# A change to a kernel

A Trainium2 kernel in raw Bass. Each change is traced through the code before it is run; then its result is given, and at the end why.

## The inputs

From the reference program:

~~~python
D_MODEL = 2048
BATCH = 1
SEQ = 128
DEPTH = 2
DEC_BATCH = 1
DEC_SEQ = 256
PAST_LEN = 128
GRID_W = 64
N_MIXERS = 2
N_NA_LAYERS = (DEPTH + 1) // 2
N_DN_LAYERS = DEPTH // 2
EPS = 1e-6
Q_BLOCK = 128
NA_HEADS = 16
NA_HEAD_DIM = D_MODEL // NA_HEADS
NA_WIDTH = NA_HEADS * NA_HEAD_DIM
NA_IN = 4 * NA_WIDTH
WIN_R = 8
WIN_C = 16
DN_K_HEADS = 16
DN_V_HEADS = 32
DN_HEAD_DIM = 128
DN_KEY_WIDTH = DN_K_HEADS * DN_HEAD_DIM
DN_VAL_WIDTH = DN_V_HEADS * DN_HEAD_DIM
DN_CONV_WIDTH = 2 * DN_KEY_WIDTH + DN_VAL_WIDTH
DN_IN = DN_CONV_WIDTH + DN_VAL_WIDTH + 4 * DN_V_HEADS
DN_CONV = 5
DN_CHUNK = 64
kernel_name = "hybrid_natten_deltanet_diffusion_step"
_drawn_inputs = setup_inputs
def setup_inputs(seed: int = 0) -> dict:
    key = jax.random.key(seed)
    ks = jax.random.split(key, 24)
    f32 = jnp.float32
    def nrm(k, shape, s=1.0):
        return jax.random.normal(k, shape, f32) * s
    dt = jnp.exp(jax.random.uniform(ks[19], (N_DN_LAYERS, 2, DN_V_HEADS), f32,
                                    jnp.log(1e-3), jnp.log(1e-1)))
    return {
        "x_prompt": nrm(ks[0], (BATCH, SEQ, D_MODEL)),
        "x_sample": nrm(ks[1], (DEC_BATCH, DEC_SEQ, D_MODEL)),
        "cache_na_k": nrm(ks[2], (DEC_BATCH, N_NA_LAYERS, PAST_LEN, NA_HEADS, NA_HEAD_DIM)),
        "cache_na_v": nrm(ks[3], (DEC_BATCH, N_NA_LAYERS, PAST_LEN, NA_HEADS, NA_HEAD_DIM)),
        "state_dn": nrm(ks[4], (DEC_BATCH, N_DN_LAYERS, 2, DN_V_HEADS, DN_HEAD_DIM, DN_HEAD_DIM), 0.1),
        "c": nrm(ks[5], (DEC_BATCH, D_MODEL)),
        "c_ctx": nrm(ks[6], (D_MODEL,)),
        "norm_w": 1.0 + nrm(ks[7], (DEPTH, D_MODEL), 0.02),
        "ada_w": nrm(ks[8], (DEPTH, D_MODEL, 3 * D_MODEL), 0.5 * D_MODEL ** -0.5),
        "ada_b": nrm(ks[9], (DEPTH, 3 * D_MODEL), 0.02),
        "na_w_in": nrm(ks[10], (N_NA_LAYERS, D_MODEL, NA_IN), D_MODEL ** -0.5),
        "na_w_out": nrm(ks[11], (N_NA_LAYERS, NA_WIDTH, D_MODEL), NA_WIDTH ** -0.5),
        "na_rpb": nrm(ks[12], (N_NA_LAYERS, NA_HEADS, 2 * WIN_R - 1, 2 * WIN_C - 1), 0.1),
        "dn_w_in": nrm(ks[13], (N_DN_LAYERS, D_MODEL, DN_IN), D_MODEL ** -0.5),
        "dn_conv_w": nrm(ks[14], (N_DN_LAYERS, DN_CONV, DN_CONV_WIDTH), DN_CONV ** -0.5),
        "dn_a_log": jnp.log(jax.random.uniform(ks[15], (N_DN_LAYERS, 2, DN_V_HEADS), f32, 1.0, 16.0)),
        "dn_dt_bias": jnp.log(jnp.expm1(dt)),
        "dn_norm_w": 1.0 + nrm(ks[16], (N_DN_LAYERS, DN_HEAD_DIM), 0.02),
        "dn_w_out": nrm(ks[17], (N_DN_LAYERS, DN_VAL_WIDTH, D_MODEL), DN_VAL_WIDTH ** -0.5),
        "final_norm_w": 1.0 + nrm(ks[18], (D_MODEL,), 0.02),
    }
def setup_inputs(seed=0):
    import zlib
    import numpy as np
    out = dict(_drawn_inputs(seed))
    spreads = {}
    factors = {'cache_na_k': 3.45,
     'cache_na_v': 2.822,
     'na_rpb': 64.0,
     'dn_norm_w': 27.072,
     'final_norm_w': 7.833}
    for name, (base, spread) in spreads.items():
        noise = np.random.default_rng([zlib.crc32(name.encode()), seed]).standard_normal(out[name].shape)
        drawn = base * np.exp(spread * noise) if base else spread * noise
        out[name] = __import__('jax').numpy.asarray(drawn.astype(out[name].dtype))
    for name, factor in factors.items():
        out[name] = (out[name] * factor).astype(out[name].dtype)
    return out
~~~

## The kernel

This version passes the check below. Parts that the changes do not touch are left out, as marked.

~~~python
from contextlib import ExitStack
import concourse.bass as bass
import numpy as np
from concourse import mybir
F32 = mybir.dt.float32
F32R = mybir.dt.float32r
ACT = mybir.ActivationFunctionType
ALU = mybir.AluOpType
AX_X = mybir.AxisListType.X
P = 128
D_MODEL = 2048
KT = D_MODEL // P
CTX = 128
LAT = 256
T = CTX + LAT
CHUNKS = T // P
# ... lines 17 to 20 left out
DN_K_HEADS = 16
# ... lines 22 to 31 left out
CONV_OUT = PADDED - 2 * PAD
# ... lines 33 to 39 left out
CONSTS = ["ident", "ones", "le", "ge", "gt", "lt", "near", "grid"]
def shape_constants():
# ... lines 42 to 46 left out
    tables = {"ident": m == i, "ones": m >= 0, "le": m <= i, "ge": m >= i, "gt": m > i, "lt": m < i,
              "near": m // 16 == i // 16, "grid": grid}
# ... lines 49 to 74 left out
    for n, item in enumerate(items):
        want = (n + 1) * len(parts) // (len(items) + 1)
        plan += parts[used:want] + [item]
        used = want
    return plan + parts[used:]
def with_ada(halves):
    plan = []
    for k in halves:
        plan += plan_fill([], [k]) + [("ada", k)]
    return plan
NA_PLAN = (with_ada([0, 1, 2, 3, 4]) + [("scores",)] + with_ada([5, 6]) + [("values",)] + plan_fill([], [7])
           + [("turn_probs",), ("ada", 7), ("attend",)])
NEWTON = 3
INVERT = [["ct"], ["p2", "p2t"], ["p4", "p4t", "x1"], ["p8t", "x2"], ["x3"], ["xt0"]]
for _n in range(1, NEWTON + 1):
    INVERT += [[f"t{_n}"], [f"xn{_n}", f"xt{_n}"]]
INVERT += [["res"], ["xf"]]
READ_BY_SCALAR = {"p2", "p2t", "p4", "p4t", "p8t", "xt0"} | {f"x{a}{n}" for a in "nt" for n in range(1, NEWTON + 1)}
_last = [("invert", n) for n in range(5, len(INVERT) - 1)] + [("recall", "A"), ("invert", len(INVERT) - 1)]
_scan = [("apply", "0"), ("apply", "A"), ("state", "A"), ("state", "0"), ("recall", "B"), ("apply", "B"), ("out",)]
DN_PLAN = (plan_fill([("decay", 0), ("decay", 1), ("broad", 1), ("decay", 2), ("broad", 2)], [0, 1])
           + plan_fill([], [2, 3, 4]) + [("norms",)] + plan_fill([], [5]) + [("gram",)]
# ... lines 97 to 102 stand in the diff
        what, arg = item[0], item[1] if len(item) > 1 else None
        if what == "decay":
            made.append((f"decay{arg}", "act"))
        elif what == "broad":
            made.append((f"broad{arg}", "act"))
        elif what == "norms":
            made += [("ss0", "act"), ("ss1", "act")]
        elif what == "gram":
            made += [(f"gram{c}", "dve") for c in range(CHUNKS)]
        elif what == "values":
            made.append((f"values{arg}", "dve"))
        elif what == "invert":
            for c in range(CHUNKS):
                made += [(f"{p}_{c}", "act" if p in READ_BY_SCALAR else "dve") for p in INVERT[arg]]
        elif what in ("recall", "apply"):
            made.append((f"{what}{arg}", "act" if what == "apply" and arg == "B" else "dve"))
        elif what == "state":
            made.append((f"state{arg}", "act" if arg == "0" else "dve"))
        elif what == "out_norm":
            made += [("on0", "act"), ("on1", "act")]
    return made
PRODUCTS = dn_products()
PRODUCT_AT = {name: n for n, (name, _) in enumerate(PRODUCTS)}
RING, RING_AT = 4, 2
assert len(PRODUCTS) % RING == 0
SCAN = {"0": (0, 0), "A": (1, 2), "B": (2, 1)}
def emit(nc, known, dram):
    steps = Steps(known)
    done = steps.done
    with ExitStack() as ctx:
# ... lines 133 to 136 left out
        banks = [ctx.enter_context(nc.psum_tensor(f"bank{n}", [P, 512], F32)) for n in range(8)]
# ... lines 138 to 144 left out
        K = {n: consts[:, j, :] for j, n in enumerate(CONSTS)}
# ... lines 146 to 155 left out
        TAB = [P, CHUNKS, 2, DN_V_HEADS]
# ... lines 157 to 159 left out
        bg = sb("bg", [P, CHUNKS, P])
        beta_now = sb("beta_now", [P, CHUNKS, 2, 2])
        g_now = sb("g_now", [P, CHUNKS, 2, 2])
# ... lines 163 to 188 left out
        V = region.take("V", [P, CHUNKS, P])
        gate_na = region.take("gate_na", [P, T])
        cache_k1 = region.take("cache_k1", [P, P])
# ... lines 192 to 194 left out
        probsT = region.take("probsT", [P, CTX + CHUNKS * LAT])
# ... lines 196 to 199 left out
        for c in range(CHUNKS):
            for name in ("mtr", "d", "e", "f", "g", "x"):
                inv[name, c] = region.take(f"inv_{name}{c}", [P, 4, P], F32R)
        overlay = Region(f32r_at - scratch_at)
        vn = {s: overlay.take(f"v_new{s}", [P, 4, P]) for s in "0AB"}
        vs = {s: overlay.take(f"v_state{s}", [P, 4, P]) for s in "0A"}
# ... lines 206 to 213 left out
        for c in range(CHUNKS):
            for name in ("c", "mt"):
                inv[name, c] = region.take(f"inv_{name}{c}", [P, 4, P])
        R = {"A": inv["mt", 1], "B": inv["mt", 2]}
# ... lines 218 to 220 left out
        dn_v = region.take("dn_v", [P, CHUNKS, 2, P])
        k_nat = region.take("k_nat", [P, CHUNKS, P])
        gram = region.take("gram", [P, 2, 2, P])
        decay = [region.take(f"decay{c}", [P, 4, P]) for c in range(CHUNKS)]
        q_dec = [None] + [region.take(f"q_dec{c}", [P, 4, P]) for c in (1, 2)]
        S = region.take("S", [P, 4, P])
# ... lines 227 to 248 left out
        def raw_wait(eng, phase, turn, k):
            n, _, per, _, _, _ = pos[phase]
            eng.wait_ge(raw_full[(n + k) % RAW_SLOTS], 16 * ((n + k) // RAW_SLOTS + 1) + turn * (16 * per // RAW_SLOTS))
            return (n + k) % RAW_SLOTS
        def split_place(phase, turn, k):
            n, m, per, split, _, _ = pos[phase]
# ... lines 255 to 259 left out
        def split_hi(act, phase, turn, k):
            raw_n, mk = split_place(phase, turn, k)
            _, _, per, split, _, _ = pos[phase]
# ... lines 263 to 274 left out
        def multiply(pe, phase, turn, k, part, hi, lo):
            raw_n, mk = split_place(phase, turn, k)
            _, m, per, split, t, tiles = pos[phase]
            tile, half = k // 2, k % 2
            bank = banks[(t + tile) % 2]
# ... lines 280 to 284 left out
            for j in range(part * each, (part + 1) * each):
# ... lines 286 to 288 left out
                nc.tensor.matmul(bank[:, 0:T], w_hi[:, slot, w], hi[:, kt, :], start=kt == 0, stop=False)
                nc.tensor.matmul(bank[:, 0:T], w_hi[:, slot, w], lo[:, kt, :], start=False, stop=False)
                last = nc.tensor.matmul(bank[:, 0:T], w_lo[:, slot, w], hi[:, kt, :], start=False, stop=kt == KT - 1)
            if part == FILL - 1:
                last.then_inc(s["halves_done"], 1)
        def tile_done(eng, phase, turn, tile):
            _, m, _, split, t, _ = pos[phase]
            eng.wait_ge(s["halves_done"], m + 2 * tile + 2 + turn * split)
            return banks[(t + tile) % 2]
        def tile_read(eng, phase, turn, tile):
            _, _, _, _, t, tiles = pos[phase]
# ... lines 300 to 302 left out
        def half_used(eng, phase, turn, k):
            n, _, per, _, _, _ = pos[phase]
            eng.wait_ge(consumed[(n + k) % RAW_SLOTS], (n + k) // RAW_SLOTS + 2 + turn * (per // RAW_SLOTS))
        def barrier(eng, me, phase):
            names = [p for p, _ in PHASES]
# ... lines 308 to 313 left out
        def ring(name):
            return banks[RING_AT + PRODUCT_AT[name] % RING]
        def ring_free(name):
            n = PRODUCT_AT[name] - RING
            before, reader = PRODUCTS[n]
            return reader, "v_newB" if before == "applyB" else before, n < 0
        def wait_steps(eng, turn, *which):
            latest = {}
            for engine, name, *back in which:
                at = steps.count(engine, name) - (steps.per_turn(engine) if back and back[0] else 0)
                latest[engine] = max(at, latest.get(engine, 0))
            for engine, at in latest.items():
                eng.wait_ge(steps.sems[engine], at + turn * steps.per_turn(engine) if steps.known else CREDIT)
# ... lines 327 to 348 left out
        def _(sp):
# ... lines 350 to 359 left out
        def _(pe):
            pe.sem_inc(s["tensor_steps"], CREDIT)
            pe.sem_inc(ada_used, 2)
            def sum_squares(pe, phase, turn):
                for k in range(KT):
                    wait_steps(pe, turn, ("act", f"square{k}"))
                    mm = nc.tensor.matmul(banks[2][:, 0:T], K["ones"], squares[:, k % 2, :], start=k == 0,
                                          stop=k == KT - 1)
                    done("pe", f"squared{k}", mm)
            def start(pe, phase, turn):
                pe.wait_ge(s["small_in"], 16 * SMALL_LOADS)
                sum_squares(pe, phase, turn)
            def ada_half(bank, weights, k):
                tile, half = k // 2, k % 2
                for j in range(HALF_K):
                    kt = half * HALF_K + j
                    mm = nc.tensor.matmul(bank[:, 2 * tile:2 * tile + 2], weights[:, j * P:(j + 1) * P],
                                          cond[:, kt, :], start=kt == 0, stop=kt == KT - 1)
                return mm
            def ada(pe, phase, turn):
                for g in range(2):
                    wait_steps(pe, turn, ("dve", f"mods{g}", 1))
                    for k in range(8):
                        slot = raw_wait(pe, phase, turn, 8 * g + k)
                        ada_half(banks[4 + g], raw[:, slot, :], k).then_inc(consumed[slot], 1)
            def na(pe, phase, turn):
                for item in NA_PLAN:
                    if item[0] == "part":
# ... lines 388 to 397 stand in the diff
                            mm = nc.tensor.matmul(banks[3 + r][:, LAT:T], q, cache_k1[:], start=True, stop=True)
                            done("pe", f"scores{r + 1}", mm)
                    elif item[0] == "values":
                        tile_read(pe, phase, turn, 2)
                        wait_steps(pe, turn, ("act", "V", 1))
                        for c in range(CHUNKS):
                            mm = nc.tensor.transpose(banks[5][:, c * P:(c + 1) * P], vT[:, c * P:(c + 1) * P], K["ident"])
                        done("pe", "values", mm)
                    elif item[0] == "turn_probs":
                        wait_steps(pe, turn, ("pool", "probs2"), ("dve", "probsT0", 1))
                        nc.tensor.transpose(banks[6][:, 0:P], probs[:, 0:P], K["ident"])
                        def turned(bank, at, c):
                            for r in range(2):
                                src = probs[:, CTX + r * T + c * P:CTX + r * T + (c + 1) * P]
                                mm = nc.tensor.transpose(bank[:, at + r * P:at + (r + 1) * P], src, K["ident"])
                            return mm
                        done("pe", "probsT0", turned(banks[6], P, 0))
                        turned(banks[2], 0, 1)
                        done("pe", "probsT1", turned(banks[2], LAT, 2))
                    elif item[0] == "attend":
                        wait_steps(pe, turn, ("dve", "probsT1"), ("act", "V"), ("pool", "cache_v1"))
# ... lines 419 to 434 left out
            def ba(pe, phase, turn):
# ... lines 436 to 439 left out
                for c in range(CHUNKS):
                    mm = nc.tensor.transpose(banks[2][:, c * P:(c + 1) * P], bgT[:, c * P:(c + 1) * P], K["ident"])
                done("pe", "bg", mm)
                wait_steps(pe, turn, ("dve", "bg"))
                for n, masks in enumerate((("le", "ge"), ("gt", "lt"), ("ones", "ones"))):
                    for c in range(CHUNKS):
                        for d in range(2):
                            at = (c * 2 + d) * DN_V_HEADS
                            mm = nc.tensor.matmul(banks[3 + n][:, at:at + DN_V_HEADS], K[masks[d]],
                                                  bg[:, c, 64 + 32 * d:96 + 32 * d], start=True, stop=True)
                    done("pe", f"sums{n}", mm)
            def dn(pe, phase, turn):
                o_bank = [banks[6], banks[7]]
                for item in DN_PLAN:
# ... lines 454 to 456 left out
                    elif what == "decay":
                        wait_steps(pe, turn, ("pool", f"g_mask{arg}"), ring_free(f"decay{arg}"))
                        for d, mask in enumerate(("gt", "lt")):
                            mm = nc.tensor.matmul(ring(f"decay{arg}")[:, 2 * d * P:(2 * d + 2) * P], K[mask],
# ... lines 461 to 463 left out
                    elif what == "broad":
                        wait_steps(pe, turn, ring_free(f"broad{arg}"))
                        mm = nc.tensor.matmul(ring(f"broad{arg}")[:], K["ones"],
                                              g_mask[:].rearrange("p v i -> p (v i)"), start=True, stop=True)
                        done("pe", f"broad{arg}", mm)
                    elif what == "norms":
                        for n in range(2):
                            wait_steps(pe, turn, ("pool", f"square{n}"), ring_free(f"ss{n}"))
                            mm = nc.tensor.matmul(ring(f"ss{n}")[:, 0:T], K["ones"], qk_sq[:, n, :], start=True, stop=True)
                            done("pe", f"ss{n}", mm)
                    elif what == "gram":
                        for c in range(CHUNKS):
                            wait_steps(pe, turn, ring_free(f"gram{c}"), ("dve", "unit1"))
                            kT = dn_qk[:, 1, c * P:(c + 1) * P]
                            bank = ring(f"gram{c}")
                            nc.tensor.matmul(bank[:, 0:P], kT, kT, start=True, stop=True)
                            nc.tensor.matmul(bank[:, P:2 * P], kT, dn_qk[:, 0, c * P:(c + 1) * P], start=True, stop=True)
                            mm = nc.tensor.transpose(bank[:, 2 * P:3 * P], kT, K["ident"])
                            done("pe", f"gram{c}", mm)
                    elif what == "values":
                        wait_steps(pe, turn, ring_free(f"values{arg}"), ("act", f"conv{2 + arg}"))
                        for c in range(CHUNKS):
                            at = c * P + (PAD if c else 0)
                            mm = nc.tensor.transpose(ring(f"values{arg}")[:, c * P:(c + 1) * P],
                                                     conv[:, arg, at:at + P], K["ident"])
                        done("pe", f"values{arg}", mm)
                    elif what == "invert":
                        for c in range(CHUNKS):
                            invert(pe, turn, arg, c)
                    elif what == "recall":
                        if arg == "B":
                            wait_steps(pe, turn, ring_free("recallB"), ("dve", "stateA"))
                        else:
                            pe.wait_ge(s["state_in"], 16 * (turn + 1) + (16 * GROUP if phase == "dn1" else 0))
                            wait_steps(pe, turn, ring_free("recallA"))
                        for d in range(2):
                            c = SCAN[arg][d]
                            mm = nc.tensor.matmul(ring(f"recall{arg}")[:, 2 * d * P:(2 * d + 2) * P],
                                                  dn_qk[:, 1, c * P:(c + 1) * P],
                                                  S[:, 2 * d:2 * d + 2, :].rearrange("p v e -> p (v e)"),
# ... lines 504 to 515 stand in the diff
                            mm = nc.tensor.matmul(ring(f"apply{arg}")[:, u * P:(u + 1) * P], inv["c", c][:, u, :],
# ... lines 517 to 525 stand in the diff
                                                  vs[arg][:, 2 * d:2 * d + 2, :].rearrange("p v e -> p (v e)"),
                                                  start=True, stop=True)
                        done("pe", f"state{arg}", mm)
                        if arg == "0":
                            outputs(pe, turn, "0")
                    elif what == "out":
                        outputs(pe, turn, "B")
                    elif what == "out_norm":
                        for v in range(2):
                            wait_steps(pe, turn, ring_free(f"on{v}"), ("act", f"o_sq{v}"))
# ... lines 536 to 546 stand in the diff
                        c, u = SCAN[step][d], 2 * d + v
                        mm = nc.tensor.matmul(o[:, c * P:(c + 1) * P], vn[step][:, u, :], decay[c][:, u, :],
                                              start=step == "A" and d == 0, stop=False, skip_group_check=True)
                        if step != "0":
                            mm = nc.tensor.matmul(o[:, c * P:(c + 1) * P], S[:, u, :], q_dec[c][:, u, :],
                                                  start=False, stop=step == "B" and d == 1, skip_group_check=True)
# ... lines 553 to 611 stand in the diff
        def _(act):
            act.sem_inc(s["scalar_steps"], CREDIT)
            def squares_of_x(act, phase, turn):
                for k in range(KT):
                    if k >= 2:
                        wait_steps(act, turn, ("pe", f"squared{k - 2}"))
                    done("act", f"square{k}", nc.scalar.activation(squares[:, k % 2, :], x[:, k, :], ACT.Square))
                wait_steps(act, turn, ("pe", f"squared{KT - 1}"))
                done("act", "log", nc.scalar.activation(logs[:], banks[2][:, 0:T], ACT.Ln, bias=bias_eps[:, 0:1],
                                                        scale=1.0 / D_MODEL))
                wait_steps(act, turn, ("act", "log"))
                done("act", "rstd", nc.scalar.activation(rstd[:], logs[:], ACT.Exp, scale=-0.5))
            def start(act, phase, turn):
                small = [(consts[:], "consts"), (cond[:], "cond"), (ada_b[:], "ada_b"), (norm_w[:], "norm_w"),
                         (cache_k[:], "cache_k"), (cache_v[:], "cache_v"),
                         (conv_w[:], "conv_w"), (alog_dt[:, 0:2], "alog_dt"), (dn_norm_w[:], "dn_norm_w")]
                for dst, name in small:
                    act.dma_start(dst, dram[name]).then_inc(s["small_in"], 16)
                act.dma_start(x[:], dram["x"]).then_inc(s["small_in"], 16)
                for row in range(ROWS):
                    for keys in range(ROWS):
                        rel = bass.AP(dram["rpb"].tensor, (ROWS - 1 - row + keys) * GRID_W * BIAS_W + GRID_W - 1,
# ... lines 634 to 654 left out
            def na(act, phase, turn):
                for item in NA_PLAN:
                    if item[0] == "part" and item[2] == 0:
                        k = item[1]
                        split_hi(act, phase, turn, k + LOOKAHEAD)
                        if k == 2:
                            bank = tile_done(act, phase, turn, 0)
                            nc.scalar.activation(qk[:, 0, :], bank[:, 0:T], ACT.Copy, scale=SCALE).then_inc(s["evacuated"], 1)
                        elif k == 4:
                            bank = tile_done(act, phase, turn, 1)
                            wait_steps(act, turn, ("pool", "cache_k1"))
                            nc.scalar.activation(qk[:, 1, :], bank[:, 0:T], ACT.Copy).then_inc(s["evacuated"], 1)
                        elif k == 6:
                            bank = tile_done(act, phase, turn, 2)
                            wait_steps(act, turn, ("pool", "cache_v1"))
                            nc.scalar.activation(vT[:], bank[:, 0:T], ACT.Copy).then_inc(s["evacuated"], 1)
                    elif item[0] == "scores":
                        for r in range(3):
                            wait_steps(act, turn, ("dve", f"max{r}"))
                            wide = slice(0, CTX) if r == 0 else slice(0, T)
                            dst = probs[:, 0:CTX] if r == 0 else probs[:, CTX + (r - 1) * T:CTX + r * T]
                            if r == 0:
                                wait_steps(act, turn, ("pe", "probsT1", 1))
                            done("act", f"exp{r}", nc.scalar.activation(
                                dst, banks[2 + r][:, wide], ACT.Exp, bias=stats[:, 0, r:r + 1],
# ... lines 680 to 683 left out
                    elif item[0] == "turn_probs":
                        bank = tile_done(act, phase, turn, 3)
                        wait_steps(act, turn, ("dve", "y", 1))
                        nc.scalar.activation(gate_na[:], bank[:, 0:T], ACT.Silu).then_inc(s["evacuated"], 1)
# ... lines 688 to 694 left out
            def ba(act, phase, turn):
                for k in range(2):
                    split_hi(act, phase, turn, k + LOOKAHEAD)
                bank = tile_done(act, phase, turn, 0)
                done("act", "exp_b", nc.scalar.activation(bt[0:64, :], bank[0:64, 0:T], ACT.Exp, scale=-1.0))
                act.wait_ge(s["small_in"], 16 * SMALL_LOADS)
                nc.scalar.activation(bt2[64:128, :], bank[64:128, 0:T], ACT.Identity,
# ... lines 702 to 709 left out
                for n, dst in enumerate((neg_egc, beta_egl, egl)):
                    wait_steps(act, turn, ("pe", f"sums{n}"))
                    done("act", f"table{n}", nc.scalar.activation(dst[:].rearrange("p c d h -> p (c d h)"),
                                                                  banks[3 + n][:, 0:CHUNKS * 2 * DN_V_HEADS], ACT.Exp))
            def dn(act, phase, turn):
# ... lines 715 to 717 left out
                act.dma_start(S[:], dram["state"][bass.ds(head, 1)].rearrange("a p u e -> p (a u) e"))\
                    .then_inc(s["state_in"], 16)
                def copy(name, dst, src, *others):
                    wait_steps(act, turn, ("pe", name), *others)
                    done("act", name, nc.scalar.activation(dst, src, ACT.Copy))
                for item in DN_PLAN:
                    what, arg = item[0], item[1] if len(item) > 1 else None
                    if what == "part" and item[2] == 0:
                        split_hi(act, phase, turn, arg + LOOKAHEAD)
                        if arg in (2, 4, 6, 8):
                            j = arg // 2 - 1
                            bank = tile_done(act, phase, turn, j)
                            wait_steps(act, turn, ("dve", f"conv{(j + 2) % 4}", j < 2))
                            nc.scalar.activation(padded[:, j % 2, PAD:PAD + CTX], bank[:, 0:CTX], ACT.Copy)
                            nc.scalar.activation(padded[:, j % 2, LAT_AT:LAT_AT + LAT], bank[:, CTX:T], ACT.Copy)\
                                .then_inc(s["evacuated"], 1)
                    if what == "part" and item[2] == 2 and arg in (2, 4, 6, 8):
                        j = arg // 2 - 1
                        wait_steps(act, turn, ("dve", f"conv{j}"))
                        if j < 2:
                            wait_steps(act, turn, ("pe", "recallB", 1), ("pool", "q_dec2", 1))
# ... lines 739 to 743 left out
                    if what == "part" and item[2] == 1 and arg == 11:
                        bank = tile_done(act, phase, turn, 4)
                        nc.scalar.activation(y_row(2 * turn), bank[:, 0:T], ACT.Silu).then_inc(s["evacuated"], 1)
                    if what == "decay":
                        wait_steps(act, turn, ("pe", f"decay{arg}"), ("pe", "outB", 1))
                        done("act", f"decay{arg}", nc.scalar.activation(decay[arg][:].rearrange("p u i -> p (u i)"),
                                                                        ring(f"decay{arg}")[:], ACT.Exp))
                    elif what == "broad":
                        wait_steps(act, turn, ("pe", f"broad{arg}"))
                        done("act", f"broad{arg}", nc.scalar.activation(q_dec[arg][:].rearrange("p u i -> p (u i)"),
                                                                        ring(f"broad{arg}")[:], ACT.Exp))
                    elif what == "norms":
                        for n in range(2):
                            wait_steps(act, turn, ("pe", f"ss{n}"))
                            done("act", f"ss{n}", nc.scalar.activation(qk_rs[:, n, :], ring(f"ss{n}")[:, 0:T], ACT.Ln,
                                                                       bias=bias_eps[:, 0:1]))
                            wait_steps(act, turn, ("act", f"ss{n}"))
                            extra = {"bias": bias_eps[:, 1:2]} if n == 0 else {}
                            done("act", f"rs{n}", nc.scalar.activation(qk_rs[:, n, :], qk_rs[:, n, :], ACT.Exp,
                                                                       scale=-0.5, **extra))
                    elif what == "invert":
                        for c in range(CHUNKS):
                            for name in INVERT[arg]:
                                if name in READ_BY_SCALAR:
                                    slot = {"p2": "f", "p2t": "g", "p4": "d", "p4t": "e", "p8t": "f"}.get(
                                        name, "g" if name.startswith("xt") else "x")
# ... lines 770 to 775 stand in the diff
                        wait_steps(act, turn, ("pe", f"apply{arg}"))
                        for u in range(4):
                            c, d = SCAN[arg][u // 2], u // 2
                            i = nc.scalar.activation(vn[arg][:, u, :], ring(f"apply{arg}")[:, u * P:(u + 1) * P],
                                                     ACT.Copy, scale=beta_now[:, c, d, u % 2:u % 2 + 1])
                        done("act", f"v_new{arg}", i)
                    elif what == "state" and arg == "0":
                        copy("state0", s_out[:].rearrange("p u e -> p (u e)"), ring("state0")[:])
                        wait_steps(act, turn, ("act", "state0"))
                        act.dma_start(dram["state_out"][bass.ds(head, 1)].rearrange("a p u e -> p (a u) e"), s_out[:])\
                            .then_inc(s["state_out"], 16)
                    elif what == "out_norm":
                        bank = tile_done(act, phase, turn, 5)
                        nc.scalar.activation(y_row(2 * turn + 1), bank[:, 0:T], ACT.Silu).then_inc(s["evacuated"], 1)
                        wait_steps(act, turn, ("pe", "outB"))
                        for v in range(2):
                            done("act", f"o_sq{v}", nc.scalar.activation(o_sq[:, v, :], banks[6 + v][:, 0:T], ACT.Square))
                        for v in range(2):
                            wait_steps(act, turn, ("pe", f"on{v}"))
                            done("act", f"on{v}", nc.scalar.activation(o_rs[:, v, :], ring(f"on{v}")[:, 0:T], ACT.Ln,
                                                                       bias=bias_eps[:, 0:1], scale=1.0 / P))
# ... lines 797 to 814 left out
        def _(dve):
# ... lines 816 to 818 left out
            def start(dve, phase, turn):
# ... lines 820 to 822 left out
                done("dve", "twice", nc.vector.tensor_scalar(twice[:], K["ident"], 2.0, None, ALU.mult))
# ... lines 824 to 852 left out
            def na(dve, phase, turn):
                for item in NA_PLAN:
                    if item[0] == "part" and item[2] == 0:
                        split_lo(dve, phase, turn, item[1] + LOOKAHEAD)
                    elif item[0] == "scores":
                        for r in range(3):
# ... lines 859 to 866 left out
                            wide = slice(0, CTX) if r == 0 else slice(0, T)
                            done("dve", f"max{r}", nc.vector.tensor_reduce(stats[:, 0, r:r + 1], banks[2 + r][:, wide],
# ... lines 869 to 872 left out
                    elif item[0] == "turn_probs":
                        for n in range(2):
                            wait_steps(dve, turn, ("pe", f"probsT{n}"), ("pe", "attend", True))
                            dst = probsT[:, 0:CTX + LAT] if n == 0 else probsT[:, CTX + LAT:CTX + 3 * LAT]
                            src = banks[6][:, 0:CTX + LAT] if n == 0 else banks[2][:]
                            done("dve", f"probsT{n}", nc.vector.tensor_copy(dst, src))
# ... lines 879 to 893 left out
            def out(dve, phase, turn, last=False):
                layer = 0 if phase == "out0" else 1
                dve.wait_ge(s["x_in"], {"out0": 16, "outA": 32, "outB": 48}[phase])
                for k in range(4):
                    if not last or k + LOOKAHEAD < 4:
                        split_lo(dve, phase, turn, k + LOOKAHEAD)
                    if k % 2:
                        tile = k // 2
                        bank = tile_done(dve, phase, turn, tile)
                        m = 2 * turn + tile
                        for g, sl in ((0, slice(0, CTX)), (1, slice(CTX, T))):
                            xs = x[:, bass.ds(m, 1), sl].rearrange("p a t -> p (a t)")
                            gate = mods[:, bass.ds(m + (layer * 3 + 2) * KT, 1), g:g + 1].rearrange("p a b -> p (a b)")
                            i = nc.vector.scalar_tensor_tensor(xs, bank[:, sl], gate, xs, ALU.mult, ALU.add)
# ... lines 908 to 932 left out
            def dn(dve, phase, turn):
# ... lines 934 to 943 left out
                for item in DN_PLAN:
                    what, arg = item[0], item[1] if len(item) > 1 else None
                    if what == "part" and item[2] == 0:
                        split_lo(dve, phase, turn, arg + LOOKAHEAD)
                        if arg in (2, 4, 6, 8):
# ... lines 949 to 954 left out
                            for t in range(CONV):
                                w = conv_w[:, bass.ds(head, 1), j, t:t + 1].rearrange("p a b -> p (a b)")
                                src = padded[:, j % 2, t:t + CONV_OUT]
                                dst = conv[:, j % 2, :]
                                if t == 0:
                                    i = nc.vector.tensor_scalar(dst, src, w, None, ALU.mult)
                                else:
                                    wait_steps(dve, turn, ("dve", f"tap{j}{t - 1}"))
                                    i = nc.vector.scalar_tensor_tensor(dst, src, w, dst, ALU.mult, ALU.add)
                                done("dve", f"tap{j}{t}" if t < CONV - 1 else f"conv{j}", i)
                    elif what == "gram":
# ... lines 966 to 969 left out
                        for c in range(CHUNKS):
                            bank = ring(f"gram{c}")
                            if c:
                                wait_steps(dve, turn, ("pe", f"gram{c}"), ("dve", f"c{c - 1}"), ("pool", f"masked{c - 1}"))
                            else:
                                wait_steps(dve, turn, ("pe", "gram0"), ("pool", "masked2", True),
                                           ("pe", "stateA", True), ("pe", "state0", True))
                            for n, masks in enumerate((("lt", "gt"), ("le", "ge"))):
                                for d in range(2):
                                    nc.vector.tensor_tensor(gram[:, d, n, :], bank[:, n * P:(n + 1) * P], K[masks[d]], ALU.mult)
                            done("dve", f"gram{c}", nc.vector.tensor_copy(k_nat[:, c, :], bank[:, 2 * P:3 * P]))
# ... lines 981 to 986 left out
                    elif what == "values":
                        wait_steps(dve, turn, ("pe", f"values{arg}"))
                        done("dve", f"values{arg}", nc.vector.tensor_copy(
                            dn_v[:, :, arg, :], ring(f"values{arg}")[:, 0:T].rearrange("p (c e) -> p c e", c=CHUNKS)))
                    elif what == "invert":
                        for c in range(CHUNKS):
                            invert(dve, turn, arg, c)
                    elif what == "recall":
                        wait_steps(dve, turn, ("pe", f"recall{arg}"))
                        for u in range(4):
                            c = SCAN[arg][u // 2]
                            i = nc.vector.scalar_tensor_tensor(R[arg][:, u, :], ring(f"recall{arg}")[:, u * P:(u + 1) * P],
                                                               table(neg_egc, c, u // 2, u % 2), dn_v[:, c, u % 2, :],
                                                               ALU.mult, ALU.add)
                        done("dve", f"recall{arg}", i)
                    elif what == "apply" and arg != "B":
                        wait_steps(dve, turn, ("act", f"v_new{arg}"))
                        for u in range(4):
                            i = nc.vector.tensor_scalar(vs[arg][:, u, :], ring(f"apply{arg}")[:, u * P:(u + 1) * P],
                                                        table(beta_egl, SCAN[arg][u // 2], u // 2, u % 2), None, ALU.mult)
                        done("dve", f"apply{arg}", i)
                    elif what == "state" and arg == "A":
                        wait_steps(dve, turn, ("pe", "stateA"), ("pe", "outA"))
                        for u in range(4):
                            i = nc.vector.scalar_tensor_tensor(S[:, u, :], S[:, u, :],
                                                               table(egl, SCAN["A"][u // 2], u // 2, u % 2),
                                                               ring("stateA")[:, u * P:(u + 1) * P], ALU.mult, ALU.add)
# ... lines 1014 to 1019 left out
            def invert(dve, turn, stage, c):
                wide = [P, 4, P]
                ident = K["ident"].unsqueeze(1).broadcast_to(wide)
                near = K["near"].unsqueeze(1).broadcast_to(wide)
                two = twice[:].unsqueeze(1).broadcast_to(wide)
                def psum(name):
                    wait_steps(dve, turn, ("pe", f"{name}_{c}"))
                    return ring(f"{name}_{c}")[:].rearrange("p (u i) -> p u i", u=4)
                if stage == 0:
                    src = psum("ct")
                    done("dve", f"mt{c}", nc.vector.tensor_tensor(inv["mt", c][:], src, ident, ALU.add))
                    done("dve", f"ct_{c}", nc.vector.tensor_tensor(inv["e", c][:], src, near, ALU.mult))
                for name in INVERT[stage]:
                    if name in ("x1", "x2", "x3"):
                        src = psum(name)
                        done("dve", f"{name}_{c}", nc.vector.tensor_tensor(inv["x", c][:], src, inv["x", c][:].bitcast(F32),
                                                                          ALU.add))
                        wait_steps(dve, turn, ("dve", f"{name}_{c}"))
                    elif name[0] == "t" or name == "res":
                        src = psum(name)
                        done("dve", f"{name}_{c}", nc.vector.scalar_tensor_tensor(
                            inv["d", c][:], src, -1.0, ident if name == "res" else two, ALU.mult, ALU.add))
                    elif name == "xf":
                        src = psum(name)
                        done("dve", f"xf_{c}", nc.vector.tensor_tensor(inv["c", c][:], src, inv["x", c][:].bitcast(F32), ALU.add))
# ... lines 1045 to 1052 left out
        def _(pool):
            pool.sem_inc(s["pool_steps"], CREDIT)
            def lone():
                pool.sem_inc(s["pool_waits"], 1)
            def start(pool, phase, turn):
                pool.wait_ge(s["small_in"], 16 * SMALL_LOADS)
                for r in range(2):
                    grid = K["grid"][:, 0:GRID_W].unsqueeze(1).broadcast_to([P, NA_HEADS * ROWS, GRID_W])
# ... lines 1061 to 1066 left out
            def na(pool, phase, turn):
# ... lines 1068 to 1077 left out
                done("pool", "cache_k1", nc.gpsimd.tensor_copy(
                    cache_k1[:], cache_k[:, bass.ds(turn, 1), :].rearrange("p a k -> p (a k)")))
# ... lines 1080 to 1109 left out
            def dn(pool, phase, turn):
                grp = 0 if phase == "dn0" else GROUP
                head = turn + grp
                def masks(c, name, pe_name, back):
                    wait_steps(pool, turn, ("pe", pe_name, back), ("dve", "g_now"))
                    lone()
                    for u in range(4):
                        d, v = u // 2, u % 2
                        i = nc.gpsimd.tensor_scalar(g_mask[:, u, :], K["le" if d == 0 else "ge"],
# ... lines 1119 to 1121 left out
                for item in DN_PLAN:
# ... lines 1123 to 1130 left out
                    elif what == "gram":
                        for c in range(CHUNKS):
                            wait_steps(pool, turn, ("dve", f"c{c}"))
                            near = K["near"].unsqueeze(1).broadcast_to([P, 4, P])
                            ident = K["ident"].unsqueeze(1).broadcast_to([P, 4, P])
# ... lines 1136 to 1139 left out
                            done("pool", f"near{c}", nc.gpsimd.tensor_tensor(inv["d", c][:], inv["c", c][:], near, ALU.mult))
                            wait_steps(pool, turn, ("pool", f"near{c}"))
                            done("pool", f"x0{c}", nc.gpsimd.tensor_tensor(inv["x", c][:], ident,
# ... lines 1143 to 1147 left out
                    elif what == "invert" and arg == 0:
                        for c in range(CHUNKS):
                            wait_steps(pool, turn, ("dve", f"mt{c}"))
                            lone()
                            done("pool", f"mtr{c}", nc.gpsimd.tensor_copy(inv["mtr", c][:], inv["mt", c][:]))
# ... lines 1153 to 1166 left out
def layouts(a):
# ... lines 1168 to 1187 left out
    state = a["state_dn"][0, 0].reshape(2, DN_K_HEADS, 2, P, P)
# ... lines 1189 to 1191 left out
    return {
# ... lines 1193 to 1205 left out
        "state": state.transpose(1, 3, 0, 2, 4).reshape(DN_K_HEADS, P, 4, P),
# ... lines 1207 to 1209 left out
def build(nc, shapes):
    def declare(nc):
        dram = {n: nc.dram_tensor(f"in_{n}", shape, F32, kind="ExternalInput").ap() for n, shape in shapes.items()}
        dram |= {n: nc.dram_tensor(f"out_{n}", shape, F32, kind="ExternalOutput").ap() for n, shape in OUTS.items()}
# ... lines 1214 to 1218 left out
def kernel(**inputs):
# ... lines 1220 to 1226 left out
    state = got["out_state_out"].reshape(DN_K_HEADS, P, 2, 2, P).transpose(2, 0, 3, 1, 4)
    return (np.ascontiguousarray(y[None, :CTX]), np.ascontiguousarray(y[None, CTX:]),
            np.ascontiguousarray(got["out_k_out"].transpose(2, 0, 1)[None, None]),
            np.ascontiguousarray(got["out_v_out"].transpose(2, 0, 1)[None, None]),
            np.ascontiguousarray(state.reshape(1, 1, 2, DN_V_HEADS, P, P)))
~~~

## The check

Each version is built for the chip and then run in the instruction-level simulator with its race detector on. The run must end, and the outputs must be finite and agree with the reference within bounds. A version can fail by a data race, a semaphore race, a deadlock, NaN or inf, wrong values, a read of memory that it has not written, or a refusal by the build. The simulator fills memory that was never written with NaN and refuses most reads of bytes that still belong to an earlier tile. The race detector takes semaphore waits and drains, with what follows from them, as order. Queue order serves between TensorE's matmuls and transposes, except in the row-tile case below; on another engine it does not order a compute instruction's write after an earlier compute instruction's read, whatever the distance. It also counts as data races, when nothing orders them, two engines on one PSUM bank and 32-partition quadrant, reads included; two matmuls from different row tiles of one tiling mode into one bank and quadrant; and two Pool instructions in which different Q7 cores both read or both write the same 16 partitions, the cores being counted from each operand's start partition. A wait on an engine's compute instruction covers its earlier compute instructions. Most reads of SBUF or PSUM bytes last written under another tensor's name are refused, padding included.

## Change 1, to the kernel above

~~~diff
--- before.py
+++ after.py
@@ -97,6 +97,16 @@
            + plan_fill([("invert", 0), ("invert", 1)], [6]) + [("values", 0)]
            + plan_fill([("invert", 2), ("invert", 3), ("invert", 4)], [7, 8]) + [("values", 1)]
            + plan_fill(_last + _scan, [9, 10, 11]) + [("out_norm",)])
+INVERT_OPERANDS = {"p2": ("e", "d"), "p2t": ("d", "e"), "p4": ("g", "f"), "p4t": ("f", "g"), "x1": ("g", "x"),
+                   "p8t": ("d", "e"), "x2": ("e", "x"), "x3": ("f", "x"), "t": ("mtr", "x"), "xn": ("g", "d"),
+                   "xt": ("d", "g"), "xf": ("g", "d")}
+INVERT_NEEDS = {"ct": [("dve", "c")], "p2": [("pool", "near"), ("dve", "ct_")], "p2t": [],
+                "p4": [("act", "p2t_")], "p4t": [], "x1": [("pool", "x0")],
+                "p8t": [("act", "p4t_")], "x2": [("dve", "x1_")], "x3": [("act", "p8t_"), ("dve", "x2_")],
+                "xt0": [("dve", "x3_")], "res": [("act", f"xt{NEWTON}_")], "xf": [("dve", "res_")]}
+for _n in range(1, NEWTON + 1):
+    INVERT_NEEDS |= {f"t{_n}": [("act", f"xt{_n - 1}_"), ("pool", "mtr")], f"xn{_n}": [("dve", f"t{_n}_")],
+                     f"xt{_n}": []}
 def dn_products():
     made = []
     for item in DN_PLAN:
@@ -388,10 +398,9 @@
                         multiply(pe, phase, turn, item[1], item[2], h_hi, h_lo)
                     elif item[0] == "scores":
                         tile_read(pe, phase, turn, 1)
-                        wait_steps(pe, turn, ("dve", "probsT1", 1))
+                        wait_steps(pe, turn, ("dve", "y", 1), ("pool", "cache_k1"))
                         mm = nc.tensor.matmul(banks[2][:, 0:CTX], qk[:, 0, 0:CTX], qk[:, 1, 0:CTX], start=True, stop=True)
                         done("pe", "scores0", mm)
-                        wait_steps(pe, turn, ("dve", "y", 1), ("pool", "cache_k1"))
                         for r in range(2):
                             q = qk[:, 0, CTX + r * P:CTX + (r + 1) * P]
                             nc.tensor.matmul(banks[3 + r][:, 0:LAT], q, qk[:, 1, CTX:T], start=True, stop=True)
@@ -504,12 +513,8 @@
                                                   start=True, stop=True)
                         done("pe", f"recall{arg}", mm)
                     elif what == "apply":
-                        wait_steps(pe, turn, ring_free(f"apply{arg}"))
-                        if arg == "0":
-                            wait_steps(pe, turn, ("dve", "values1"))
-                        else:
-                            wait_steps(pe, turn, ("dve", f"recall{arg}"))
-                        wait_steps(pe, turn, ("dve", f"xf_{CHUNKS - 1}"))
+                        wait_steps(pe, turn, ring_free(f"apply{arg}"), ("dve", f"xf_{CHUNKS - 1}"),
+                                   ("dve", "values1" if arg == "0" else f"recall{arg}"))
                         for u in range(4):
                             c = SCAN[arg][u // 2]
                             rhs = dn_v[:, 0, u % 2, :] if arg == "0" else R[arg][:, u, :]
@@ -517,9 +522,9 @@
                                                   rhs, start=True, stop=True)
                         done("pe", f"apply{arg}", mm)
                     elif what == "state":
-                        wait_steps(pe, turn, ring_free(f"state{arg}"), ("dve", f"apply{arg}"))
                         if arg == "A":
                             outputs(pe, turn, "A")
+                        wait_steps(pe, turn, ring_free(f"state{arg}"), ("dve", f"apply{arg}"))
                         for d in range(2):
                             mm = nc.tensor.matmul(ring(f"state{arg}")[:, 2 * d * P:(2 * d + 2) * P],
                                                   k_nat[:, SCAN[arg][d], :],
@@ -536,11 +541,8 @@
                             mm = nc.tensor.matmul(ring(f"on{v}")[:, 0:T], K["ones"], o_sq[:, v, :], start=True, stop=True)
                             done("pe", f"on{v}", mm)
             def outputs(pe, turn, step):
-                wait_steps(pe, turn, ("act", f"v_new{step}"), ("pool", "masked2"))
-                if step != "0":
-                    wait_steps(pe, turn, ("pool", "q_dec2"))
-                if step == "A":
-                    wait_steps(pe, turn, ("dve", "o_n1", 1))
+                wait_steps(pe, turn, ("act", f"v_new{step}"), ("pool", "masked2"), ("pool", "q_dec2"), ("dve", "xf_2"),
+                           ("dve", "o_n1", True))
                 for v in range(2):
                     o = banks[6 + v]
                     for d in range(2):
@@ -553,59 +555,30 @@
                 done("pe", f"out{step}", mm)
             def invert(pe, turn, stage, c):
                 g = {n: inv[n, c] for n in ("c", "mt", "mtr", "d", "e", "f", "g", "x")}
+                def out_of(name):
+                    wait_steps(pe, turn, ring_free(f"{name}_{c}"), *[(e, f"{n}{c}") for e, n in INVERT_NEEDS[name]])
+                    return ring(f"{name}_{c}")
                 def four(name, lhs, rhs, wide=False):
-                    wait_steps(pe, turn, ring_free(f"{name}_{c}"))
+                    bank = out_of(name)
                     for u in range(4):
-                        a, b = g[lhs][:, u, :], g[rhs][:, u, :]
-                        if wide:
-                            b = b.bitcast(F32)
-                        mm = nc.tensor.matmul(ring(f"{name}_{c}")[:, u * P:(u + 1) * P], a, b, start=True, stop=True)
+                        b = g[rhs][:, u, :]
+                        mm = nc.tensor.matmul(bank[:, u * P:(u + 1) * P], g[lhs][:, u, :], b.bitcast(F32) if wide else b,
+                                              start=True, stop=True)
                     done("pe", f"{name}_{c}", mm)
                 def turned(name, src):
-                    wait_steps(pe, turn, ring_free(f"{name}_{c}"))
+                    bank = out_of(name)
                     for u in range(4):
                         a = g[src][:, u, :]
-                        if src == "x":
-                            a = a.bitcast(F32)
-                        mm = nc.tensor.transpose(ring(f"{name}_{c}")[:, u * P:(u + 1) * P], a, K["ident"])
+                        mm = nc.tensor.transpose(bank[:, u * P:(u + 1) * P], a.bitcast(F32) if src == "x" else a, K["ident"])
                     done("pe", f"{name}_{c}", mm)
-                if stage == 0:
-                    wait_steps(pe, turn, ("dve", f"c{c}"))
-                    turned("ct", "c")
-                elif stage == 1:
-                    wait_steps(pe, turn, ("pool", f"near{c}"), ("dve", f"ct_{c}"))
-                    four("p2", "e", "d")
-                    four("p2t", "d", "e")
-                elif stage == 2:
-                    wait_steps(pe, turn, ("act", f"p2t_{c}"), ("pool", f"x0{c}"))
-                    four("p4", "g", "f")
-                    four("p4t", "f", "g")
-                    four("x1", "g", "x")
-                elif stage == 3:
-                    wait_steps(pe, turn, ("act", f"p4t_{c}"), ("dve", f"x1_{c}"))
-                    four("p8t", "d", "e")
-                    four("x2", "e", "x")
-                elif stage == 4:
-                    wait_steps(pe, turn, ("act", f"p8t_{c}"), ("dve", f"x2_{c}"))
-                    four("x3", "f", "x")
-                elif stage == 5:
-                    wait_steps(pe, turn, ("dve", f"x3_{c}"))
-                    turned("xt0", "x")
-                elif stage < len(INVERT) - 2:
-                    n, second = (stage - 6) // 2 + 1, (stage - 6) % 2
-                    if not second:
-                        wait_steps(pe, turn, ("act", f"xt{n - 1}_{c}"), ("pool", f"mtr{c}"))
-                        four(f"t{n}", "mtr", "x")
+                for name in INVERT[stage]:
+                    if name in ("ct", "xt0"):
+                        turned(name, "c" if name == "ct" else "x")
+                    elif name == "res":
+                        four(name, "mt", "x", wide=True)
                     else:
-                        wait_steps(pe, turn, ("dve", f"t{n}_{c}"))
-                        four(f"xn{n}", "g", "d")
-                        four(f"xt{n}", "d", "g")
-                elif stage == len(INVERT) - 2:
-                    wait_steps(pe, turn, ("act", f"xt{NEWTON}_{c}"))
-                    four("res", "mt", "x", wide=True)
-                else:
-                    wait_steps(pe, turn, ("dve", f"res_{c}"))
-                    four("xf", "g", "d")
+                        kind = name if name in INVERT_OPERANDS else name.rstrip("0123456789")
+                        four(name, *INVERT_OPERANDS[kind])
             run(pe, "pe", {"start": start, "ada": ada, "na": na, "out0": out, "norm1": sum_squares, "ba": ba,
                            "dn0": dn, "outA": out, "dn1": dn, "outB": out, "norm2": sum_squares})
         @block.scalar
@@ -770,6 +743,8 @@
                                     if name == "xt0":
                                         wait_steps(act, turn, ("dve", f"x1_{c}"))
                                     others = [("pe", f"xt{name[2:]}_{c}")] if name.startswith("xn") else []
+                                    if name == "p4":
+                                        others = [("pool", f"x0{c}")]
                                     copy(f"{name}_{c}", inv[slot, c][:].rearrange("p u i -> p (u i)"),
                                          ring(f"{name}_{c}")[:], *others)
                     elif what == "apply":
~~~

### Trace

1. Hunks in order.
- Module tables: `INVERT_OPERANDS` and `INVERT_NEEDS` name the operand slots and waits of each inversion product.
- `scores`: the wait on `("dve","probsT1",1)` before the `banks[2]` matmul goes, and `("dve","y",1), ("pool","cache_k1")` moves up.
- `apply`: three waits become one call.
- `state`: `outputs(pe, turn, "A")` moves ahead of the wait on `ring_free("stateA")` and dve `applyA`. It touches banks 6 and 7, `vn["A"]`, `decay`, `S` and `q_dec`.
- `outputs`: the same waits for every step, plus `xf_2`.
- PE `invert`: the waits move from the stage to the product. It touches slots c, mt, mtr, d, e, f, g, x and ring banks 2 to 5.
- ACT `invert`: the copy of `p4` gains a wait on pool `x0{c}`.

2. Name lookup. `NEWTON` and `INVERT` are bound earlier. Stages run ct; p2, p2t; p4, p4t, x1; p8t, x2; x3; xt0; t1; xn1, xt1; and so on to res; xf.
- `kind` keeps x1, p2, p4, x2, x3, p2t, p4t, p8t and xf, because they are keys. t1 becomes "t", xn3 becomes "xn", xt2 becomes "xt".
- ct, xt0 and res take their own branches. Every name has an `INVERT_NEEDS` entry, the loop adding t, xn and xt for 1 to 3.
- Strings form as `c0`, `near0`, `ct_0`, `x00` and `mtr0`, and these match the names given to `done` in DVE, Pool and ACT. The lookup closes.

3. Scores. Could `banks[2]` be overwritten while DVE copies the previous turn's `probsT1` out of it?
- The printed DVE copy for n = 1 reads `banks[2][:]`. PE `attend` waits for `("dve","probsT1")`.
- The line that makes `y` is left out. Its name and ACT's wait on it before rewriting `gate_na` put it at the gated attention output, after `attend`. A wait on an engine's later step covers the earlier copy.
- Could the earlier pool wait deadlock? `tile_read` for tile 1 precedes it. ACT's evacuation of tile 1 itself waits for `("pool","cache_k1")`, so the value is already on its way. It closes there.

4. Apply. For "0" the set is ring_free, `xf_2` and `values1`; for A and B the last is recall. `wait_steps` keeps the maximum per engine, so one call waits for the same counts that three calls did. A back flag from `ring_free` applies only to its own tuple. Nothing is lost.

5. Outputs "A" before dve `applyA`. What did that wait supply?
- The matmuls read `vn["A"]`, written by ACT and followed by `done("act","v_newA")`, which is waited for.
- `decay` is covered by `masked2`, and `q_dec` by `q_dec2`.
- `S` arrived before recallA through `pe.wait_ge(s["state_in"], ...)` on this same engine.
- dve `applyA` writes only `vs["A"]`, which `outputs` does not read. The state matmuls do read it, and their wait still stands directly before them.
- Can DVE change `S` too early? It waits for `("pe","stateA"), ("pe","outA")`. `outputs` preceded the state matmuls before as well, so the numbering of outA and stateA is unchanged.

6. Banks 6 and 7. The ring uses `RING_AT + n % 4`, banks 2 to 5, so it never meets them. The previous turn's reader is covered by `("dve","o_n1",True)` at step A. Step A carries the `start` flag for d = 0, and the scan order is state A, then state 0, then out. So "0" and "B" accumulate onto an opened group as before. Their added waits ask for things step A already obtained, and `xf_2` was obtained at apply. No cycle arises.

7. Inversion, c = 0, stages 0 to 2.
- ct waits for dve `c0`. p2 waits for `near0` and `ct_0`, which write d and e; p2t reuses both.
- p4 waits for act `p2t_0`, which covers f and g. p4t reads the same pair. x1 reads g and x, and waits for pool `x00`.
- Before, PE waited for x0 ahead of p4. Pool's x0 step directly follows a self-wait on `near{c}`, which suggests it reads d, though the operand line is cut. ACT's copy of p4 writes d. Can it overtake that read? The new `others = [("pool", f"x0{c}")]` stops it, and `copy` passes it to `wait_steps`.
- ACT's p4t copy replaces e. Its readers p2 and p2t precede `("pe","p4t_0")` on TensorE, and a PE wait covers them. Its DVE writer was waited for at p2.
- Does the ACT wait form a cycle? Pool's x0 belongs to its gram item, ahead of its invert work, and the old PE wait already required it at this point.

8. Stages 3 to 5.
- p8t reads d and e after act `p4t_0`; p4 is earlier on ACT. It no longer names dve `x1_0` in its own waits. It reads no x, and its copy goes to f, whose readers p4 and p4t came earlier on PE.
- x2 reads e and x after `x1_0`, where the removed wait now stands. x3 waits for `p8t_0` and `x2_0`. xt0 waits for `x3_0`.
- ACT's write of xt0 into g follows PE xt0, hence PE x1, its last reader.
- DVE's in-place write of x for x1 follows PE x1, which followed pool x0. That chain reaches both the write and the read of x.

9. Newton, first and last.
- t1 waits for act `xt0_0` and `mtr0`. DVE writes t1 into d after PE t1, which follows p8t's read of d. xn1 waits for `t1_0`, and xt1 reuses g and d.
- ACT copies xn1 into x only after `xt1` on PE, since that `others` line remains; the new `if` fires only for p4.
- t3 has `xt2_0`, and res has `xt3_0`, which covers xn3 in x. res passes `wide=True`, so x is bitcast to F32 beside mt, as before. xf waits for `res_0` and reads g and d.
- For c = 2 the names differ only in the suffix.

10. Ring reuse. Does p8t's missing x1 wait let PE enter a bank still being read? Each product first calls `ring_free(f"{name}_{c}")`, which names the product four places back with its reader. For p8t_0 in stage 3 the four before are p4t_1's successors x1_1, p4_2, p4t_2 and x1_2, so the target is x1_1, read by DVE, and the wait is on `("dve","x1_1")`. For ct the reader step is `ct_`, which follows `mt` on DVE, so both reads are covered. No PSUM sharing opens.

11. Other accesses that leaned on removed waits. DVE recallA writes R over `inv["mt",1]`. Pool's mtr read of it was waited for by t1, and res by PE order. DVE xf writes c after PE xf. Pool's near read of c was waited for at p2. The overlay `vn` is written after apply, behind all xf steps. These close.

12. Weighing. No new buffer, operand dtype or step number appears, so space and legality are unchanged. The riskiest new access is ACT's p4 copy into d beside Pool's x0, closed by `others = [("pool", f"x0{c}")]`. Next is the earlier `outputs("A")`, closed by the waits on `v_newA`, `q_dec2` and `o_n1`. What stays unseen is where `y` stands in DVE's queue. The forecast is that the version passes.

Verdict before the run: it passes the check (chance of passing: 93 in 100).

### Result

The version passed the check.

## Why change 1 passed

A near version failed with a data race:

~~~text
RaceCondition: Single-core race (core 0)
WRITE(inv_d2_82) without proper synchronization with prior op READ(inv_d2_82) which is Pool instruction #320, but this WRITE is only synchronized with Pool instructions through #319.
Prior Instruction I-7280 :  PL TensorTensor wait:S[pool_steps]>=R[Pool_tmp_7277] out=[dt.float32r@inv_x2_86_set:[[512, 128], [1, 512]]] in=[dt.float32@consts_set:[[1024, 128], [0, 4], [1, 128]], dt.float32@inv_d2_82_set:[[512, 128], [1, 512]]] op=AluOpType.subtract  update:S[pool_steps]++1
[cut]
~~~

From that version to this one:

~~~diff
--- before.py
+++ after.py
@@ -744,4 +744,6 @@
                                         wait_steps(act, turn, ("dve", f"x1_{c}"))
                                     others = [("pe", f"xt{name[2:]}_{c}")] if name.startswith("xn") else []
+                                    if name == "p4":
+                                        others = [("pool", f"x0{c}")]
                                     copy(f"{name}_{c}", inv[slot, c][:].rearrange("p u i -> p (u i)"),
                                          ring(f"{name}_{c}")[:], *others)
~~~

The easiest place to break is ACT's copy of `p4` into slot `d`. Pool's x0 step, ending in `done("pool", f"x0{c}", ...)`, reads `inv["d", c]`. The old PE code waited for `("pool", f"x0{c}")` before `p4`, so ACT's wait on PE `p4` also covered that read. The new table gives `p4` only `("act", "p2t_")` and moves `("pool", "x0")` to `x1`. PE can therefore finish `p4` for chunk 2 with only `near2` of Pool behind it.

The line that restores the order is `others = [("pool", f"x0{c}")]` under `if name == "p4":`. The near version differs only by lacking these two lines. Its message names a WRITE of `inv_d2_82` against Pool instruction #320, a subtract that reads `inv_d2_82` and writes `inv_x2_86`, with Pool known only through #319. That is x0 for chunk 2; the write is likely ACT's `p4_2` copy and #319 likely `near2`, since the message is cut.

The deciding rule comes from the message and the stated check: a write on another engine needs a wait that covers the earlier read. Pool's own `near{c}` write to `d` comes before x0, and the inversion's other writes to `d` come later, behind PE products that follow `x1`, whose wait covers x0.

On a chip. No chip run of this version is shown, and a pass in the simulator leaves that open.

The trace in hindsight. The forecast was right. Step 7 decided it: it asked whether ACT's `p4` copy can overtake Pool's read of `d` and closed it with the added wait. Step 7 inferred the read of `d` from a left-out operand line; the message now prints that operand. Step 3 rested on a left-out line for where `y` stands. The pass agrees with its reading in the simulator, without printing that line. The ring target of step 10 recounts correctly: `x1_1`, `p4_2`, `p4t_2`, `x1_2` are the four products before `p8t_0`.

To carry over. When a wait moves from a whole stage to the single product that reads the data, check which writes on other engines relied on the old wait for an earlier read of the slot they overwrite, and give those writes their own wait.
